# Two-layer modulated feed-forward and gated-attention step with float32 split matmuls

A Trainium2 kernel in Tile, and a series of changes to it. Each change is traced through the code, then its result is given.

The kernel queues its work as `Job` generators, each with zero or more 1024-column weight chunks, and `step` advances the current generator to its next `yield`. Weights arrive by DMA into a four-slot "raw" ring; ScalarE writes a rounded `hi` copy and VectorE the remainder `lo`, and `mm3` adds three products in PSUM. The attention function interleaves phases for 24 head-and-row units with `fill` steps, which draw on the queued q/k, gate and branch jobs; a column job's evac runs in the step that opens the next job. Most tags, among them "qf", "kf", "QA" and "sc", have one slot, while "t" has four. The instructions are issued under `tc.manual_schedule()`, and Tile supplies the semaphores and gives a slot on once every access to the old tile is done.

## The inputs

The reference program's inputs, by name, type and shape:

~~~text
x_prompt: float32 [1, 128, 1024]
x_sample: float32 [1, 256, 1024]
cache_k: float32 [1, 2, 128, 8, 128]
cache_v: float32 [1, 2, 128, 8, 128]
c: float32 [1, 1024]
c_ctx: float32 [1024]
w_mod: float32 [2, 1024, 9216]
b_mod: float32 [2, 9216]
g_norm: float32 [2, 3, 1024]
ffn1_w13: float32 [2, 1024, 5632]
ffn1_w2: float32 [2, 2816, 1024]
w_in: float32 [2, 1024, 7168]
sgu_gain: float32 [2, 1024]
w_spatial: float32 [2, 4, 128, 128]
b_spatial: float32 [2, 4, 128]
lam: float32 [2, 4, 64]
subln_gain: float32 [2, 128]
w_branch_a: float32 [2, 1024, 1024]
w_branch_b: float32 [2, 1024, 1024]
w_out: float32 [2, 1024, 1024]
ffn2_w13: float32 [2, 1024, 5632]
ffn2_w2: float32 [2, 2816, 1024]
g_final: float32 [1024]
~~~

## The kernel

This version passes the check below.

~~~python
import math
from contextlib import ExitStack
import concourse.bass as bass
import concourse.tile as tile
from concourse import mybir
from concourse.masks import make_identity
from concourse._compat import with_exitstack
F32 = mybir.dt.float32
F32R = mybir.dt.float32r
AF = mybir.ActivationFunctionType
ALU = mybir.AluOpType
AX = mybir.AxisListType
P = 128
D = 1024
KD = 8
NT = 384
DEPTH = 2
NFF = 22
NH = 8
GRID_W = 64
EPS = 1e-6
SWAP16 = [(i + 16) % 32 for i in range(32)]
RAW_BUFS = 4
PER_HEAD = 27
LO_LAG = 3
ORDER = [(c[0], int(c[1:])) for c in "S0 B0 F1 E0 T1 F2 C0 F3 O2 F2 P1 F1 X2".split()]
W_BUFS = 4
SH1, SC1, GT1, SH2, SC2, GT2, SH3, SC3, GT3 = range(9)
TOK = ((1, 0, 256), (0, 256, 384))
CTXS = slice(256, 384)
LATS = slice(0, 256)
@with_exitstack
def hybrid_step(
    ctx: ExitStack,
    tc: tile.TileContext,
    a: dict,
):
    nc = tc.nc
    T, V, S, G = nc.tensor, nc.vector, nc.scalar, nc.gpsimd
    cp = ctx.enter_context(tc.tile_pool(name="cp", bufs=1))
    sp = ctx.enter_context(tc.tile_pool(name="sp", bufs=1))
    pp = ctx.enter_context(tc.tile_pool(name="pp", bufs=1, space=bass.MemoryType.PSUM))
    def ps_mm():
        return pp.tile([P, 512], F32, tag="mm", name="mm", bufs=4)
    def tmp(w=NT):
        return sp.tile([P, w], F32, tag="t", name="t", bufs=4)
    def tiny(w, tag="y"):
        return sp.tile([P, w], F32, tag=tag, name=tag, bufs=6)
    ident = cp.tile([P, P], F32, name="ident")
    ones = cp.tile([P, P], F32, name="ones")
    epst = cp.tile([P, 1], F32, name="epst")
    nhalf = cp.tile([P, 4], F32, name="nhalf")
    cos_t = cp.tile([P, 256], F32, name="cos_t")
    sin_t = cp.tile([P, 256], F32, name="sin_t")
    cond = cp.tile([P, KD, 2], F32, name="cond")
    scond = cp.tile([P, KD, 32], F32, name="scond")
    bmod = cp.tile([P, DEPTH, 9, KD], F32, name="bmod")
    gnorm = cp.tile([P, DEPTH, 3, KD], F32, name="gnorm")
    sgain = cp.tile([P, DEPTH, KD], F32, name="sgain")
    sublng = cp.tile([P, DEPTH], F32, name="sublng")
    gfin = cp.tile([P, KD], F32, name="gfin")
    neglam = cp.tile([P, DEPTH], F32, name="neglam")
    modT = cp.tile([P, DEPTH, 9, KD, 2], F32, name="modT")
    amod = cp.tile([P, 3, KD, 2], F32, name="amod")
    x = cp.tile([P, KD, NT], F32, name="x")
    h_hi = cp.tile([P, KD, NT], F32R, name="h_hi")
    h_lo = cp.tile([P, KD, NT], F32R, name="h_lo")
    def slot(i, shape, dt=F32):
        return sp.tile(shape, dt, tag=f"S{i}", name=f"S{i}")
    jobs = []
    chunks = []
    events = []
    class Job:
        def __init__(self, keys, gen, mods=(), pre=None):
            self.first = len(chunks)
            chunks.extend(keys)
            self.n = len(keys)
            self.gen = gen
            self.mods = mods
            jobs.append(self)
    raw_of = {}
    split_of = {}
    st = {"loaded": 0, "done": 0, "split": 0, "job": 0, "cur": None}
    order = []
    gone = set()
    def plan_order():
        seen = set()
        upto = 0
        def see(key):
            if key not in seen:
                seen.add(key)
                order.append(key)
        for j in jobs:
            for m in j.mods:
                see(m)
            if j.n:
                lim = min(len(chunks), j.first + max(j.n, 1) + W_BUFS - 1)
                if j.n > W_BUFS:
                    lim = min(len(chunks), j.first + W_BUFS)
                while upto < lim:
                    see(chunks[upto][:-1])
                    upto += 1
                while upto < min(len(chunks), j.first + j.n + W_BUFS - 1):
                    see(chunks[upto][:-1])
                    upto += 1
    def dram_of(key):
        ap = a[key[0]]
        for i in key[1:]:
            ap = ap[i]
        return ap
    def load_next():
        while st["loaded"] < len(order) and st["loaded"] < st["done"] + RAW_BUFS:
            key = order[st["loaded"]]
            t = sp.tile([P, 2048], F32, tag="raw", name="raw", bufs=RAW_BUFS)
            nc.sync.dma_start(out=t, in_=dram_of(key))
            raw_of[key] = t
            st["loaded"] += 1
    def pair_done(key):
        del raw_of[key]
        gone.add(key)
        while st["done"] < st["loaded"] and order[st["done"]] in gone:
            st["done"] += 1
        load_next()
    later = []
    def defer(fn, n):
        later.append([n, fn])
    def run_later(n=1):
        for e in later:
            e[0] -= n
        while later and later[0][0] <= 0:
            later.pop(0)[1]()
    def split_upto(c):
        c = min(c, len(chunks) - 1)
        while st["split"] <= c:
            i = st["split"]
            key = chunks[i]
            half = key[-1]
            raw = raw_of[key[:-1]][:, half * 1024:(half + 1) * 1024]
            hi = sp.tile([P, 1024], F32R, tag="whi", name="whi", bufs=W_BUFS)
            lo = sp.tile([P, 1024], F32R, tag="wlo", name="wlo", bufs=W_BUFS)
            S.activation(out=hi, in_=raw, func=AF.Copy)
            def low(hi=hi, lo=lo, raw=raw, key=key, half=half):
                V.tensor_tensor(out=lo, in0=raw, in1=hi.bitcast(F32), op=ALU.subtract)
                if half == 1:
                    pair_done(key[:-1])
            defer(low, LO_LAG)
            split_of[i] = (hi, lo)
            st["split"] += 1
    def w_get(c):
        if c >= st["split"] - 1:
            split_upto(c)
            run_later(99)
        split_upto(c + W_BUFS - 1)
        return split_of.pop(c)
    bg = []
    def run_bg(n=1):
        for _ in range(n):
            if bg:
                bg.pop(0)()
    def step():
        while True:
            if st["cur"] is None:
                if st["job"] >= len(jobs):
                    return False
                j = jobs[st["job"]]
                st["job"] += 1
                st["cur"] = j.gen(j.first)
                if j.n:
                    run_bg(1)
            try:
                next(st["cur"])
                run_later()
                return True
            except StopIteration:
                st["cur"] = None
    def fill(n):
        for _ in range(n):
            if not step():
                return
    def run_until(job_index):
        while st["job"] < job_index or (st["job"] == job_index and st["cur"] is not None):
            if not step():
                return
    def mm3(ps, w_hi, w_lo, r_hi, r_lo, first, last):
        T.matmul(ps, lhsT=w_hi, rhs=r_hi, start=first, stop=False)
        T.matmul(ps, lhsT=w_lo, rhs=r_hi, start=False, stop=False)
        T.matmul(ps, lhsT=w_hi, rhs=r_lo, start=False, stop=last)
    def col_job(key, rhs, evac):
        def gen(c):
            hi, lo = w_get(c)
            ps = ps_mm()
            r_hi, r_lo = rhs()
            for kt in range(KD):
                sl = slice(kt * P, (kt + 1) * P)
                mm3(ps[:, :NT], hi[:, sl], lo[:, sl], r_hi[:, kt, :], r_lo[:, kt, :], kt == 0, kt == KD - 1)
                yield
            evac(ps[:, :NT])
        Job([key], gen)
    def group_job(keys, rhs, evacs, make):
        def gen(c):
            n = len(keys)
            split_upto(c + n - 1)
            run_later(99)
            ws = [split_of.pop(c + i) for i in range(n)]
            pss = [ps_mm() for _ in range(n)]
            r_hi, r_lo = rhs()
            for kt in range(KD):
                for k2 in range(2):
                    make(kt + k2)
                if kt == KD - 2:
                    split_upto(c + W_BUFS - 1)
                    run_later(99)
                sl = slice(kt * P, (kt + 1) * P)
                for (hi, lo), ps in zip(ws, pss):
                    mm3(ps[:, :NT], hi[:, sl], lo[:, sl], r_hi[:, kt, :], r_lo[:, kt, :], kt == 0, kt == KD - 1)
                    yield
            for ps, e in zip(pss, evacs):
                e(ps[:, :NT])
        Job(keys, gen)
    def tokmajor_job(keys, lhs, evac, mods=None):
        state = {}
        def mk(i):
            def gen(c):
                hi, lo = w_get(c)
                if i == 0:
                    state["ps"] = [ps_mm() for _ in range(3)]
                l_hi, l_lo = lhs()
                for k2 in range(2):
                    kt = 2 * i + k2
                    sl = slice(k2 * 512, (k2 + 1) * 512)
                    for j in range(3):
                        ts_ = slice(j * P, (j + 1) * P)
                        ps = state["ps"][j]
                        first, last = kt == 0, kt == KD - 1
                        T.matmul(ps, lhsT=l_hi[:, kt, ts_], rhs=hi[:, sl], start=first, stop=False)
                        T.matmul(ps, lhsT=l_hi[:, kt, ts_], rhs=lo[:, sl], start=False, stop=False)
                        T.matmul(ps, lhsT=l_lo[:, kt, ts_], rhs=hi[:, sl], start=False, stop=last)
                        if j == 0:
                            yield
                        elif j == 1:
                            yield
                        else:
                            yield
                            yield
                if i == 3:
                    for j in range(3):
                        evac(j, state["ps"][j])
            return gen
        for i in range(4):
            Job([keys[i]], mk(i))
            if mods:
                mods.put()
    def split_act(dst_hi, dst_lo, src, lag=1):
        S.activation(out=dst_hi, in_=src, func=AF.Copy)
        def low():
            V.tensor_tensor(out=dst_lo, in0=src, in1=dst_hi.bitcast(F32), op=ALU.subtract)
        if lag:
            defer(low, lag)
        else:
            low()
    def mod_keys(l, pc):
        return [("w_mod", l, pc, j) for j in range(4)]
    def mod_finish(l, pc):
        if pc in (SC1, SC2, SC3):
            i = pc // 3
            V.scalar_tensor_tensor(
                out=amod[:, i], in0=modT[:, l, pc], scalar=1.0,
                in1=gnorm[:, l, i, :].unsqueeze(2).to_broadcast([P, KD, 2]), op0=ALU.add, op1=ALU.mult)
        elif pc in (GT1, GT2, GT3):
            V.tensor_scalar(out=modT[:, l, pc], in0=modT[:, l, pc], scalar1=0.5, scalar2=None, op0=ALU.mult)
    def mod_piece(l, pc):
        big = pp.tile([P, 2, 512], F32, tag="sc", name="sc")
        ps = big[:, 0, :256]
        for j in range(4):
            key = ("w_mod", l, pc, j)
            raw = raw_of[key]
            for k2 in range(2):
                kt = 2 * j + k2
                for c in range(4):
                    T.matmul(
                        ps[32 * c:32 * c + 32, :],
                        lhsT=scond[:, kt, :],
                        rhs=raw[:, k2 * 1024 + c * 256:k2 * 1024 + (c + 1) * 256],
                        start=kt == 0, stop=kt == KD - 1,
                        tile_position=(0, 32 * c),
                    )
            pair_done(key)
            yield
        m = tmp(256)
        S.activation(out=m, in_=ps, func=AF.Copy)
        yield
        tp = big[:, 1, :256].rearrange("p (f c n) -> p f c n", f=2, c=4)
        for f in range(2):
            T.transpose(out=big[:, 1, f * P:(f + 1) * P], in_=m[:, f * P:(f + 1) * P], identity=ident)
        dst = modT[:, l, pc].rearrange("p (c f) n -> p c f n", f=2)
        b = bmod[:, l, pc].rearrange("p (c f) -> p c f", f=2)
        for f in range(2):
            V.tensor_tensor(
                out=dst[:, :, f, :], in0=tp[:, f, :, 0:2],
                in1=b[:, :, f:f + 1].to_broadcast([P, 4, 2]), op=ALU.add)
        mod_finish(l, pc)
        yield
    def mod_piece_v(l, pc):
        acc0 = sp.tile([P, 1024], F32, tag="KA", name="acc0")
        acc1 = [sp.tile([P, 512], F32, tag=t, name="acc1") for t in ("KL", "kf")]
        parts = [(0, slice(0, 1024), acc0), (1, slice(0, 512), acc1[0]), (1, slice(512, 1024), acc1[1])]
        for j in range(4):
            key = ("w_mod", l, pc, j)
            raw = raw_of[key]
            for k2 in range(2):
                kt = 2 * j + k2
                for n, cols, acc in parts:
                    src = raw[:, k2 * 1024 + cols.start:k2 * 1024 + cols.stop]
                    s = scond[:, kt, n:n + 1]
                    if kt == 0:
                        V.tensor_scalar(out=acc, in0=src, scalar1=s, scalar2=None, op0=ALU.mult)
                    else:
                        V.scalar_tensor_tensor(
                            out=acc, in0=src, scalar=s, in1=acc, op0=ALU.mult, op1=ALU.add)
                if k2 == 1:
                    pair_done(key)
                yield
        big = pp.tile([P, 2, 512], F32, tag="sc", name="sc")
        srcs = [acc0[:, 0:512], acc0[:, 512:1024], acc1[0], acc1[1]]
        for g in range(4):
            T.matmul(
                big[32 * g:32 * g + 32, 0, :], lhsT=ones[:, 0:32], rhs=srcs[g], start=True, stop=True,
                tile_position=(0, 32 * g))
        ms = [tmp(256), tmp(256)]
        for f in range(2):
            S.activation(out=ms[f], in_=big[:, 0, f * 256:(f + 1) * 256], func=AF.Copy)
        yield
        for b in range(4):
            T.transpose(
                out=big[:, 1, b * P:(b + 1) * P], in_=ms[b // 2][:, (b % 2) * P:(b % 2 + 1) * P], identity=ident)
        tp = big[:, 1, :].rearrange("p (b n f x) -> p n f b x", b=4, n=2, f=2)
        dst = modT[:, l, pc].rearrange("p (f b) n -> p f b n", f=2)
        bm = bmod[:, l, pc].rearrange("p (f b) -> p f b", f=2)
        for n in range(2):
            V.tensor_tensor(out=dst[:, :, :, n], in0=tp[:, n, :, :, 0], in1=bm, op=ALU.add)
        mod_finish(l, pc)
        yield
    class Mods:
        def __init__(self, pieces=(), pieces_v=()):
            self.todo = []
            for l, pc in pieces:
                it = [None, mod_piece]
                ks = mod_keys(l, pc)
                for n in range(6):
                    self.todo.append((it, l, pc, ks[n:n + 1]))
            for l, pc in pieces_v:
                it = [None, mod_piece_v]
                ks = mod_keys(l, pc)
                for n in range(10):
                    self.todo.append((it, l, pc, ks[n // 2:n // 2 + 1] if n % 2 == 0 else []))
        def take(self):
            it, l, pc, ks = self.todo.pop(0)
            def go():
                if it[0] is None:
                    it[0] = it[1](l, pc)
                next(it[0])
            return go, ks
        def put(self, n=1):
            for _ in range(n):
                if not self.todo:
                    return
                go, ks = self.take()
                def gen(c, go=go):
                    go()
                    return iter(())
                Job([], gen, mods=ks)
        def rest(self):
            self.put(len(self.todo))
    nst = {}
    def norm_sq(dt):
        if dt == 0:
            nst["acc"] = sp.tile([P, NT], F32, tag="at", name="acc")
            S.activation(out=nst["acc"], in_=x[:, dt, :], func=AF.Square)
            return
        sq = tmp()
        S.activation(out=sq, in_=x[:, dt, :], func=AF.Square)
        if dt < KD - 1:
            V.tensor_tensor(out=nst["acc"], in0=nst["acc"], in1=sq, op=ALU.add)
        else:
            nst["last"] = sq
    def rsqrt(v, w, E):
        r = tiny(w, "yr")
        e = tiny(w, "ye")
        G.tensor_tensor(out=r, in0=v, in1=nhalf[:, 0:w], op=ALU.pow)
        E.tensor_tensor(out=e, in0=v, in1=r, op=ALU.mult)
        if E is G:
            G.tensor_tensor(out=e, in0=e, in1=r, op=ALU.mult)
            G.tensor_scalar(out=e, in0=e, scalar1=-0.5, scalar2=1.5, op0=ALU.mult, op1=ALU.add)
            G.tensor_tensor(out=r, in0=e, in1=r, op=ALU.mult)
        else:
            E.scalar_tensor_tensor(out=e, in0=e, scalar=-0.5, in1=r, op0=ALU.mult, op1=ALU.mult)
            E.scalar_tensor_tensor(out=r, in0=e, scalar=1.5, in1=r, op0=ALU.add, op1=ALU.mult)
        return r
    def norm_stats0():
        nst["st"] = pp.tile([P, 2, 3, 2], F32, tag="ms", name="ms")
        for j in range(3):
            sl = slice(j * P, (j + 1) * P)
            T.matmul(nst["st"][:, 0, j, :], lhsT=nst["acc"][:, sl], rhs=ones[:, 0:2], start=True, stop=True)
        nst["v"] = tiny(3, "yv")
        V.tensor_scalar(
            out=nst["v"], in0=nst["st"][:, 0, :, 0], scalar1=1.0 / D, scalar2=EPS, op0=ALU.mult, op1=ALU.add)
    def norm_stats():
        stt = nst["st"]
        for j in range(3):
            sl = slice(j * P, (j + 1) * P)
            T.matmul(stt[:, 1, j, :], lhsT=nst["last"][:, sl], rhs=ones[:, 0:2], start=True, stop=True)
        v = nst["v"]
        V.scalar_tensor_tensor(
            out=v, in0=stt[:, 1, :, 0], scalar=1.0 / D, in1=v, op0=ALU.mult, op1=ALU.add)
        nst["r"] = rsqrt(v, 3, V)
    def norm_bcast():
        r = nst["r"]
        rb = pp.tile([P, NT], F32, tag="ms", name="ms")
        dg = tmp()
        for j in range(3):
            sl = slice(j * P, (j + 1) * P)
            V.tensor_scalar(out=dg[:, sl], in0=ident, scalar1=r[:, j:j + 1], scalar2=None, op0=ALU.mult)
            T.matmul(rb[:, sl], lhsT=ones, rhs=dg[:, sl], start=True, stop=True)
        nst["rb"] = rb
        nst["made"] = set()
        nst["t"] = {}
    def make_h(l, i, pc_sh):
        def make_t(kt):
            rb = nst["rb"]
            t = tmp()
            for n, s0, s1 in TOK:
                V.scalar_tensor_tensor(
                    out=t[:, s0:s1], in0=x[:, kt, s0:s1], scalar=amod[:, i, kt, n:n + 1],
                    in1=rb[:, s0:s1], op0=ALU.mult, op1=ALU.mult)
            nst["t"][kt] = t
        def make(kt):
            for k2 in range(kt, min(kt + 2, KD)):
                if k2 not in nst["t"]:
                    make_t(k2)
            if kt >= KD or kt in nst["made"]:
                return
            nst["made"].add(kt)
            t = nst["t"][kt]
            bias = modT[:, l, pc_sh, kt, :]
            if kt == 0:
                for n, s0, s1 in TOK:
                    S.activation(
                        out=h_hi[:, kt, s0:s1], in_=t[:, s0:s1], func=AF.Identity, bias=bias[:, n:n + 1])
                for n, s0, s1 in TOK:
                    V.scalar_tensor_tensor(
                        out=h_lo[:, kt, s0:s1], in0=t[:, s0:s1], scalar=bias[:, n:n + 1],
                        in1=h_hi[:, kt, s0:s1].bitcast(F32), op0=ALU.add, op1=ALU.subtract)
            else:
                for n, s0, s1 in TOK:
                    S.activation(out=t[:, s0:s1], in_=t[:, s0:s1], func=AF.Identity, bias=bias[:, n:n + 1])
                split_act(h_hi[:, kt, :], h_lo[:, kt, :], t, 0)
        return make
    def rhs_h():
        return h_hi, h_lo
    def norm_job(make, mods):
        steps = [mods.take() for _ in range(3)]
        def gen(c):
            norm_stats0()
            steps[0][0]()
            norm_stats()
            steps[1][0]()
            steps[2][0]()
            norm_bcast()
            make(0)
            return iter(())
        Job([], gen, mods=[k for _, ks in steps for k in ks])
    def update_x(l, pc, dt, ps):
        for n, s0, s1 in TOK:
            V.scalar_tensor_tensor(
                out=x[:, dt, s0:s1], in0=ps[:, s0:s1], scalar=modT[:, l, pc, dt, n:n + 1],
                in1=x[:, dt, s0:s1], op0=ALU.mult, op1=ALU.add)
        norm_sq(dt)
    def ffn(l, i, w13, w2, mods, first=3):
        g_hi, g_lo = {}, {}
        pc_sh, pc_gt = 3 * i, 3 * i + 2
        def g_tile(f):
            b = f // 8
            if b not in g_hi:
                g_hi[b] = slot(2 * b, [P, 8, NT], F32R)
                g_lo[b] = slot(2 * b + 1, [P, 8, NT], F32R)
            return g_hi[b][:, f % 8, :], g_lo[b][:, f % 8, :]
        s_of = {}
        def gate_evac(f):
            def e(ps):
                s = tmp()
                S.activation(out=s, in_=ps, func=AF.Silu)
                s_of[f] = s
            return e
        def up_evac(f):
            def e(ps):
                s = s_of.pop(f)
                hi, lo = g_tile(f)
                V.tensor_tensor(out=s, in0=s, in1=ps, op=ALU.mult)
                split_act(hi, lo, s)
            return e
        keys, evs = [], []
        for f in range(NFF):
            keys += [(w13, l, f, 0), (w13, l, f, 1)]
            evs += [gate_evac(f), up_evac(f)]
        group_job(keys[:first], rhs_h, evs[:first], make_h(l, i, pc_sh))
        for c in range(first, 2 * NFF):
            col_job(keys[c], rhs_h, evs[c])
            if c == first and l == 0 and i == 0:
                Job([], lambda c: iter_once(small_loads))
            if c % 2 == 0:
                mods.put()
        pst = {}
        def mk(ci):
            def gen(c):
                hi, lo = w_get(c)
                for t in range(8):
                    dt, kt = divmod(ci * 8 + t, NFF)
                    if kt == 0:
                        pst["ps"] = ps_mm()
                    ps = pst["ps"]
                    sl = slice(t * P, (t + 1) * P)
                    a_hi, a_lo = g_tile(kt)
                    mm3(ps[:, :NT], hi[:, sl], lo[:, sl], a_hi, a_lo, kt == 0, kt == NFF - 1)
                    yield
                    if kt == NFF - 1:
                        update_x(l, pc_gt, dt, ps[:, :NT])
            return gen
        for ci in range(NFF):
            Job([(w2, l, ci // 2, ci % 2)], mk(ci))
            mods.put()
        assert not mods.todo
    def mixer(l, mods):
        lam_init = 0.8 - 0.6 * math.exp(-0.3 * l)
        m = {}
        def u_evac(f):
            def e(ps):
                if "u" not in m:
                    m["u"] = slot(0, [P, KD, NT])
                S.activation(out=m["u"][:, f, :], in_=ps, func=AF.Gelu_apprx_tanh)
            return e
        def zv_evac(hf):
            def e(j, ps):
                if "zv" not in m:
                    m["zv"] = slot(1, [P, 3, D])
                    m["ssq"] = tiny(6, "ys")
                z = m["zv"][:, j, hf * 512:(hf + 1) * 512]
                S.activation(out=z, in_=ps, func=AF.Gelu_apprx_tanh)
                S.activation(out=ps, in_=z, func=AF.Square, accum_out=m["ssq"][:, 2 * j + hf:2 * j + hf + 1])
            return e
        def sgu_prep():
            m["ws"] = sp.tile([P, 4, P], F32, tag="e", name="ws", bufs=2)
            nc.sync.dma_start(out=m["ws"], in_=a["w_spatial"][l])
            m["bb"] = sp.tile([P, 4, P], F32, tag="e", name="bb", bufs=2)
            nc.sync.dma_start(out=m["bb"], in_=a["b_spatial"][l].partition_broadcast(P))
        def sgu_norm():
            q = m["ssq"].rearrange("p (j f) -> p j f", f=2)
            v = tiny(3, "yv")
            V.tensor_tensor(out=v, in0=q[:, :, 0], in1=q[:, :, 1], op=ALU.add)
            V.tensor_scalar(out=v, in0=v, scalar1=1.0 / D, scalar2=EPS, op0=ALU.mult, op1=ALU.add)
            m["r"] = rsqrt(v, 3, G)
        def sgu_scale(j):
            V.tensor_scalar(
                out=m["zv"][:, j, :], in0=m["zv"][:, j, :], scalar1=m["r"][:, j:j + 1],
                scalar2=None, op0=ALU.mult)
        def sgu_block(cb):
            def f():
                if "a" not in m:
                    m["a"] = (slot(2, [P, KD, NT], F32R), slot(3, [P, KD, NT], F32R))
                ps = pp.tile([P, 3, P], F32, tag="tp", name="tp")
                g = cb // 2
                for j in range(3):
                    T.matmul(
                        ps[:, j, :], lhsT=m["zv"][:, j, cb * P:(cb + 1) * P], rhs=m["ws"][:, g, :],
                        start=True, stop=True)
                t = tmp()
                V.scalar_tensor_tensor(
                    out=t.rearrange("p (j q) -> p j q", j=3), in0=ps, scalar=sgain[:, l, cb:cb + 1],
                    in1=m["bb"][:, g:g + 1, :].to_broadcast([P, 3, P]), op0=ALU.mult, op1=ALU.add)
                V.tensor_tensor(out=t, in0=t, in1=m["u"][:, cb, :], op=ALU.mult)
                split_act(m["a"][0][:, cb, :], m["a"][1][:, cb, :], t)
            return f
        def flush_bg():
            while bg:
                run_bg(1)
            run_later(99)
        qf, kf, qa, ka, kl, vc = {}, {}, {}, {}, {}, {}
        def rope(lat):
            sw = tmp(256)
            V.stream_shuffle(out=sw, in_=lat, mask=SWAP16)
            V.tensor_tensor(out=sw, in0=sw, in1=sin_t, op=ALU.mult)
            V.tensor_tensor(out=lat, in0=lat, in1=cos_t, op=ALU.mult)
            V.tensor_tensor(out=lat, in0=lat, in1=sw, op=ALU.add)
        def q_evac(h):
            def e(ps):
                qf[h] = sp.tile([P, NT], F32, tag="qf", name="qf")
                S.activation(out=qf[h], in_=ps, func=AF.Copy)
                rope(qf[h][:, LATS])
            return e
        def k_evac(h):
            def e(ps):
                t = sp.tile([P, 512], F32, tag="kf", name="kf")
                nc.sync.dma_start(out=t[:, 0:P], in_=a["cache_k"][l, h])
                S.activation(out=t[:, P:512], in_=ps, func=AF.Copy)
                nc.sync.dma_start(out=a["new_k"][l, h], in_=t[:, 384:512])
                rope(t[:, P:384])
                kf[h] = t
                if h == 0:
                    build(0)
            return e
        def build(h):
            q, k = qf.pop(h), kf.pop(h)
            qa[h] = sp.tile([P, 2, NT], F32R, tag="QA", name="QA")
            ka[h] = sp.tile([P, 2, 512], F32R, tag="KA", name="KA")
            kl[h] = sp.tile([P, 512], F32R, tag="KL", name="KL")
            lower, upper = slice(0, 64), slice(64, 128)
            for i, own, oth in ((0, lower, upper), (1, upper, lower)):
                S.activation(out=qa[h][own, i, :], in_=q[own, :], func=AF.Copy)
                V.tensor_copy(out=ka[h][own, i, :], in_=k[own, :])
                S.activation(out=ka[h][oth, i, :], in_=k[own, :], func=AF.Copy)
                V.tensor_tensor(
                    out=qa[h][oth, i, :], in0=q[own, :], in1=qa[h][own, i, :].bitcast(F32), op=ALU.subtract)
                V.tensor_tensor(
                    out=kl[h][own, :], in0=k[own, :], in1=ka[h][own, i, :].bitcast(F32), op=ALU.subtract)
            vc[h] = sp.tile([P, P], F32, tag="vc", name="vc", bufs=2)
            nc.sync.dma_start(out=vc[h], in_=a["cache_v"][l, h])
        def v_evac(hf):
            def e(j, ps):
                if "v" not in m:
                    m["v"] = slot(1, [P, 3, D])
                sl = slice(hf * 512, (hf + 1) * 512)
                if j == 1:
                    V.tensor_copy(out=m["v"][:, j, sl], in_=ps)
                else:
                    S.activation(out=m["v"][:, j, sl], in_=ps, func=AF.Copy)
                if j == 2:
                    nc.sync.dma_start(out=a["new_v"][l][:, sl], in_=m["v"][:, 2, sl])
            return e
        tg = {}
        def gate_evac(which, f):
            def e(ps):
                if which == 0:
                    if "ma" not in m:
                        m["ma"] = slot(0, [P, KD, NT])
                    t = m["ma"][:, f, :]
                else:
                    if f % 2 == 0:
                        tg["t"] = sp.tile([P, 2, NT], F32, tag="QA", name="tg")
                    t = tg["t"][:, f % 2, :]
                S.activation(out=t, in_=ps, func=AF.Tanh, scale=0.5)
            return e
        def a_rhs():
            flush_bg()
            return m["a"]
        def a_evac(f):
            def e(ps):
                V.scalar_tensor_tensor(
                    out=m["ma"][:, f, :], in0=m["ma"][:, f, :], scalar=1.0, in1=ps, op0=ALU.add, op1=ALU.mult)
            return e
        def b_evac(f):
            def e(ps):
                if "mg" not in m:
                    m["mg"] = (slot(2, [P, KD, NT], F32R), slot(3, [P, KD, NT], F32R))
                t = tg["t"][:, f % 2, :]
                V.scalar_tensor_tensor(out=t, in0=t, scalar=1.0, in1=ps, op0=ALU.add, op1=ALU.mult)
                V.tensor_tensor(out=t, in0=t, in1=m["ma"][:, f, :], op=ALU.add)
                split_act(m["mg"][0][:, f, :], m["mg"][1][:, f, :], t)
            return e
        def wk(pair, half):
            return ("w_in", l, pair, half)
        prep = lambda: sgu_prep()
        Job([], lambda c: iter_once(prep))
        group_job([wk(0, 0), wk(0, 1), wk(1, 0)], rhs_h, [u_evac(f) for f in range(3)], make_h(l, 1, SH2))
        def push_sgu():
            bg.append(sgu_norm)
            bg.append(lambda: (sgu_scale(0), sgu_scale(1)))
            bg.append(lambda: (sgu_scale(2), sgu_block(0)()))
            for cb in range(1, KD):
                bg.append(sgu_block(cb))
        col_job(wk(1, 1), rhs_h, u_evac(3))
        tokmajor_job([wk(4, 0), wk(4, 1), wk(5, 0), wk(5, 1)], rhs_h, zv_evac(0), mods)
        tokmajor_job([wk(6, 0), wk(6, 1), wk(7, 0), wk(7, 1)], rhs_h, zv_evac(1), mods)
        Job([], lambda c: iter_once(push_sgu))
        for f in range(4, 8):
            col_job(wk(f // 2, f % 2), rhs_h, u_evac(f))
            mods.put()
        col_job(wk(8, 0), rhs_h, q_evac(0))
        mods.put()
        col_job(wk(8, 1), rhs_h, k_evac(0))
        vk = [wk(16 + i // 2, i % 2) for i in range(8)]
        tokmajor_job(vk[:4], rhs_h, lambda j, ps: (flush_bg() if j == 0 else None, v_evac(0)(j, ps)))
        tokmajor_job(vk[4:], rhs_h, v_evac(1))
        mods.rest()
        att_start = len(jobs)
        side = []
        for f in range(0, KD, 2):
            side += [("ga", f), ("ga", f + 1), ("ba", f), ("ba", f + 1)]
        pos, hq = 0, 1
        qk_job = {}
        while side or hq < NH:
            if hq < NH and (not side or pos + 8 > PER_HEAD * hq - 31):
                col_job(wk(8 + hq, 0), rhs_h, q_evac(hq))
                col_job(wk(8 + hq, 1), rhs_h, k_evac(hq))
                qk_job[hq] = len(jobs)
                hq += 1
                pos += 16
            else:
                kind, f = side.pop(0)
                if kind == "ga":
                    col_job(wk(20 + f // 2, f % 2), rhs_h, gate_evac(0, f))
                else:
                    col_job(("w_branch_a", l, f // 2, f % 2), a_rhs, a_evac(f))
                pos += 8
        att_end = len(jobs)
        def rhs_b():
            return m["b"]
        def rhs_m():
            return m["mg"]
        for f in range(0, KD, 2):
            for d in range(2):
                col_job(wk(24 + f // 2, d), rhs_h, gate_evac(1, f + d))
            for d in range(2):
                col_job(("w_branch_b", l, f // 2, d), rhs_b, b_evac(f + d))
        for f in range(KD):
            col_job(("w_out", l, f // 2, f % 2), rhs_m, lambda ps, f=f: update_x(l, GT2, f, ps))
        units = [(h, j) for h in range(NH) for j in range(3)]
        us = {}
        def phase_s(n):
            h, j = units[n]
            keys = slice(0, 384) if j < 2 else slice(384, 512)
            nk = keys.stop - keys.start
            sc = pp.tile([P, 2, 512], F32, tag="sc", name="sc")
            js = slice(j * P, (j + 1) * P)
            for i in range(2):
                rows = slice(i * 64, (i + 1) * 64)
                T.matmul(sc[:, i, 0:nk], lhsT=qa[h][:, i, js], rhs=ka[h][:, i, keys], start=True, stop=False)
                T.matmul(sc[:, i, 0:nk], lhsT=qa[h][rows, i, js], rhs=kl[h][rows, keys], start=False, stop=True)
            mx = tiny(2, "ym")
            V.tensor_reduce(out=mx, in_=sc[:, :, 0:nk], op=ALU.max, axis=AX.X)
            V.tensor_scalar(out=mx, in0=mx, scalar1=-0.125, scalar2=None, op0=ALU.mult)
            us[n] = dict(sc=sc, mx=mx, nk=nk)
        def phase_e(n):
            u = us[n]
            sc, mx, nk = u["sc"], u["mx"], u["nk"]
            e = sp.tile([P, 2, NT], F32, tag="e", name="e", bufs=2)
            z = tiny(2, "yz")
            for i in range(2):
                S.activation(
                    out=e[:, i, 0:nk], in_=sc[:, i, 0:nk], func=AF.Exp, scale=0.125,
                    bias=mx[:, i:i + 1], accum_out=z[:, i:i + 1])
            u.update(e=e, z=z)
        def phase_c(n):
            u = us[n]
            e, z, nk = u["e"], u["z"], u["nk"]
            c = tiny(1, "yc")
            V.reciprocal(out=c, in_=z[:, 1:2])
            V.scalar_tensor_tensor(
                out=c, in0=z[:, 0:1], scalar=neglam[:, l:l + 1], in1=c, op0=ALU.mult, op1=ALU.mult)
            V.scalar_tensor_tensor(
                out=e[:, 0, 0:nk], in0=e[:, 1, 0:nk], scalar=c, in1=e[:, 0, 0:nk], op0=ALU.mult, op1=ALU.add)
        def phase_t(n):
            u = us[n]
            nk = u["nk"]
            tp = pp.tile([P, NT], F32, tag="tp", name="tp")
            for b in range(nk // P):
                sl = slice(b * P, (b + 1) * P)
                T.transpose(out=tp[:, sl], in_=u["e"][:, 0, sl], identity=ident)
            at = sp.tile([P, NT], F32, tag="at", name="at", bufs=1)
            S.activation(out=at[:, 0:nk], in_=tp[:, 0:nk], func=AF.Copy)
            u["at"] = at
        def phase_p(n):
            h, j = units[n]
            u = us[n]
            at = u["at"]
            hs = slice(h * P, (h + 1) * P)
            if j == 2:
                vs = [m["v"][:, 2, hs]]
            else:
                vs = [vc[h], m["v"][:, 0, hs], m["v"][:, 1, hs]]
            o = ps_mm()[:, 0:P]
            for b, vv in enumerate(vs):
                T.matmul(o, lhsT=at[:, b * P:(b + 1) * P], rhs=vv, start=b == 0, stop=b == len(vs) - 1)
            junk = tmp(P)
            ms = tiny(1, "yo")
            S.activation(out=junk, in_=o, func=AF.Square, scale=1.0 / math.sqrt(P), accum_out=ms)
            z2 = tiny(1, "y2")
            G.tensor_tensor(out=z2, in0=u["z"][:, 0:1], in1=u["z"][:, 0:1], op=ALU.mult)
            G.tensor_scalar(out=z2, in0=z2, scalar1=EPS, scalar2=None, op0=ALU.mult)
            G.tensor_tensor(out=z2, in0=z2, in1=ms, op=ALU.add)
            u["r"] = rsqrt(z2, 1, G)
            u["o"] = o
        def phase_o(n):
            u = us[n]
            ob = tmp(P)
            S.activation(out=ob, in_=u["o"], func=AF.Copy, scale=u["r"])
            u["ob"] = ob
        def phase_x(n):
            h, j = units[n]
            u = us.pop(n)
            if "b" not in m:
                m["b"] = (slot(4, [P, KD, NT], F32R), slot(5, [P, KD, NT], F32R))
            tp = pp.tile([P, P], F32, tag="ms", name="ms")
            T.transpose(out=tp, in_=u["ob"], identity=ident)
            js = slice(j * P, (j + 1) * P)
            hi, lo = m["b"][0][:, h, js], m["b"][1][:, h, js]
            S.activation(out=hi, in_=tp, func=AF.Copy, scale=sublng[:, l:l + 1])
            V.scalar_tensor_tensor(
                out=lo, in0=tp, scalar=sublng[:, l:l + 1], in1=hi.bitcast(F32), op0=ALU.mult, op1=ALU.subtract)
        def attention():
            nu = len(units)
            for n in range(nu + 3):
                for what, arg in ORDER:
                    if what == "F":
                        fill(arg)
                        continue
                    u = n - arg
                    if not 0 <= u < nu:
                        continue
                    if what == "B":
                        h = units[u][0] + 1
                        if units[u][1] == 2 and h < NH:
                            run_until(qk_job[h])
                            build(h)
                        continue
                    dict(S=phase_s, E=phase_e, C=phase_c, T=phase_t, P=phase_p, O=phase_o, X=phase_x)[what](u)
            run_until(att_end)
        return att_start, attention
    def iter_once(f):
        f()
        return iter(())
    def small_loads():
        for t, n in ((sgain, "sgu_gain"), (sublng, "subln_gain"), (gfin, "g_final"), (cos_t, "cos"), (sin_t, "sin")):
            nc.sync.dma_start(out=t, in_=a[n])
        lamb = sp.tile([P, DEPTH, 4, 64], F32, tag="e", name="lamb", bufs=2)
        nc.sync.dma_start(out=lamb.rearrange("p l r d -> p (l r d)"), in_=a["lam"].partition_broadcast(P))
        lp = tmp(256).rearrange("p (l r d) -> p l r d", l=2, r=2)
        lv = lamb.rearrange("p l (r two) d -> p l r two d", two=2)
        V.tensor_tensor(out=lp, in0=lv[:, :, :, 0, :], in1=lv[:, :, :, 1, :], op=ALU.mult)
        le = tiny(4, "yl")
        le3 = le.rearrange("p (l r) -> p l r", l=2)
        V.tensor_reduce(out=le3, in_=lp, op=ALU.add, axis=AX.X)
        S.activation(out=le, in_=le, func=AF.Exp)
        V.tensor_tensor(out=neglam, in0=le3[:, :, 1], in1=le3[:, :, 0], op=ALU.subtract)
        for l in range(DEPTH):
            lam_init = 0.8 - 0.6 * math.exp(-0.3 * l)
            V.tensor_scalar(out=neglam[:, l:l + 1], in0=neglam[:, l:l + 1], scalar1=-lam_init, scalar2=None, op0=ALU.add)
            V.tensor_scalar(out=sublng[:, l:l + 1], in0=sublng[:, l:l + 1], scalar1=1.0 - lam_init, scalar2=None, op0=ALU.mult)
    def start_job():
        def gen(c):
            n = 0
            for pc in (SC1, SH1):
                for _ in mod_piece(0, pc):
                    n += 1
                    if n == 6:
                        norm_stats0()
                        norm_stats()
                    if n == 8:
                        norm_bcast()
                    if n == 9:
                        split_upto(1)
                        run_later(99)
            make_h(0, 0, SH1)(0)
            yield
        Job([], gen, mods=mod_keys(0, SC1) + mod_keys(0, SH1))
    start_job()
    marks = []
    ffn(0, 0, "ffn1_w13", "ffn1_w2", Mods((), [(0, p) for p in (GT1, SC2, SH2, SC3)]), first=2)
    mods = Mods([(0, GT2), (0, SH3)])
    norm_job(make_h(0, 1, SH2), mods)
    marks.append(mixer(0, mods))
    mods = Mods([(0, GT3)], [(1, SC1), (1, SH1)])
    norm_job(make_h(0, 2, SH3), mods)
    ffn(0, 2, "ffn2_w13", "ffn2_w2", mods)
    mods = Mods([(1, GT1)], [(1, p) for p in (SC2, SH2, SC3)])
    norm_job(make_h(1, 0, SH1), mods)
    ffn(1, 0, "ffn1_w13", "ffn1_w2", mods)
    mods = Mods([(1, GT2), (1, SH3)])
    norm_job(make_h(1, 1, SH2), mods)
    marks.append(mixer(1, mods))
    mods = Mods([(1, GT3)])
    norm_job(make_h(1, 2, SH3), mods)
    ffn(1, 2, "ffn2_w13", "ffn2_w2", mods)
    plan_order()
    order.insert(7, order.pop(8))
    with tc.manual_schedule():
        make_identity(nc, ident)
        V.memset(ones, 1.0)
        V.memset(nhalf, -0.5)
        V.memset(scond, 0.0)
        nc.scalar.dma_start(out=cond, in_=a["cond"])
        load_next()
        for kt in range(0, KD, 4):
            nc.sync.dma_start(out=x[:, kt:kt + 4, :], in_=a["x"][:, kt:kt + 4, :])
        S.activation(out=scond[:, :, 0:2], in_=cond, func=AF.Silu)
        for t, n in ((bmod, "b_mod"), (gnorm, "g_norm")):
            nc.scalar.dma_start(out=t, in_=a[n])
        for dt in range(KD):
            norm_sq(dt)
        for start, att in marks:
            run_until(start)
            att()
        while step():
            pass
        run_later(99)
        norm_stats0()
        norm_stats()
        norm_bcast()
        y = slot(0, [P, KD, NT])
        for dt in range(KD):
            V.scalar_tensor_tensor(
                out=y[:, dt, :], in0=x[:, dt, :], scalar=gfin[:, dt:dt + 1], in1=nst["rb"],
                op0=ALU.mult, op1=ALU.mult)
            nc.sync.dma_start(out=a["y"][:, dt, :], in_=y[:, dt, :])
def _cols(w, n0, n):
    L = w.shape[0]
    t = w[:, :, n0:n0 + n].reshape(L, 8, 128, n // 256, 2, 128)
    return t.transpose(0, 3, 2, 4, 1, 5).reshape(L, n // 256, 128, 2048)
def _rows(w, n0):
    L = w.shape[0]
    t = w[:, :, n0:n0 + 1024].reshape(L, 2, 4, 128, 2, 512)
    return t.transpose(0, 4, 1, 3, 2, 5).reshape(L, 4, 128, 2048)
def kernel(**inputs):
    import numpy as np
    import concourse.bacc as _bacc
    import concourse.tile as _tile
    from concourse import mybir as _mybir
    from concourse.bass_utils import run_bass_kernel_spmd as _run
    i = {k: np.asarray(v) for k, v in inputs.items()}
    c = np.ascontiguousarray
    L = DEPTH
    arr = {}
    xa = np.concatenate([i["x_sample"][0], i["x_prompt"][0]], axis=0)
    arr["x"] = xa.T.reshape(8, 128, 384).transpose(1, 0, 2)
    arr["cond"] = np.stack([i["c_ctx"], i["c"][0]], axis=1).reshape(8, 128, 2).transpose(1, 0, 2)
    arr["w_mod"] = i["w_mod"].reshape(L, 4, 2, 128, 9, 1024).transpose(0, 4, 1, 3, 2, 5).reshape(L, 9, 4, 128, 2048)
    arr["b_mod"] = i["b_mod"].reshape(L, 9, 8, 128).transpose(3, 0, 1, 2)
    arr["g_norm"] = i["g_norm"].reshape(L, 3, 8, 128).transpose(3, 0, 1, 2)
    for n in ("ffn1", "ffn2"):
        w = i[n + "_w13"].reshape(L, 8, 128, 2, 22, 128)
        arr[n + "_w13"] = w.transpose(0, 4, 2, 3, 1, 5).reshape(L, 22, 128, 2048)
        w = i[n + "_w2"].reshape(L, 22, 128, 8, 128).transpose(0, 3, 1, 2, 4).reshape(L, 11, 16, 128, 128)
        arr[n + "_w2"] = w.transpose(0, 1, 3, 2, 4).reshape(L, 11, 128, 2048)
    w = i["w_in"]
    qk = w[:, :, 2048:4096].reshape(L, 8, 128, 2, 8, 128).transpose(0, 4, 2, 3, 1, 5).reshape(L, 8, 128, 2048)
    arr["w_in"] = np.concatenate(
        [_cols(w, 0, 1024), _rows(w, 1024), qk, _rows(w, 4096), _cols(w, 5120, 1024), _cols(w, 6144, 1024)], axis=1)
    for n in ("w_branch_a", "w_branch_b", "w_out"):
        arr[n] = _cols(i[n], 0, 1024)
    arr["sgu_gain"] = i["sgu_gain"].reshape(L, 8, 128).transpose(2, 0, 1)
    arr["w_spatial"] = i["w_spatial"].transpose(0, 3, 1, 2)
    arr["b_spatial"] = i["b_spatial"].reshape(L, 4, 128)
    arr["lam"] = i["lam"].reshape(L * 4 * 64)
    arr["subln_gain"] = i["subln_gain"].T
    arr["g_final"] = i["g_final"].reshape(8, 128).T
    arr["cache_k"] = i["cache_k"][0].transpose(0, 2, 3, 1)
    arr["cache_v"] = i["cache_v"][0].transpose(0, 2, 1, 3)
    n = np.arange(256)
    row, col = (n // GRID_W).astype(np.float32), (n % GRID_W).astype(np.float32)
    fr = np.float32(10000.0) ** (-np.arange(0, 32, 2, dtype=np.float32) / np.float32(32))
    p = np.arange(128)
    ang = np.where(((p % 64) < 32)[:, None], row[None, :], col[None, :]) * fr[p % 16][:, None]
    arr["cos"] = np.cos(ang).astype(np.float32)
    arr["sin"] = (np.where((p % 32) < 16, -1.0, 1.0)[:, None] * np.sin(ang)).astype(np.float32)
    outs = {"y": (128, 8, 384), "new_k": (L, 8, 128, 128), "new_v": (L, 128, 1024)}
    nc = _bacc.Bacc("TRN2", target_bir_lowering=False, num_devices=1)
    arrays, aps = {}, {}
    for k, v in arr.items():
        arrays[f"in_{k}"] = c(v)
        aps[k] = nc.dram_tensor(f"in_{k}", v.shape, _mybir.dt.float32, kind="ExternalInput").ap()
    for k, s in outs.items():
        aps[k] = nc.dram_tensor(f"out_{k}", s, _mybir.dt.float32, kind="ExternalOutput").ap()
    with _tile.TileContext(nc) as tc:
        hybrid_step(tc, aps)
    r = _run(nc, [arrays], core_ids=[0])
    o = {k: r.results[0][f"out_{k}"] for k in outs}
    y = o["y"].transpose(2, 1, 0).reshape(384, 1024)
    new_k = o["new_k"].transpose(0, 3, 1, 2)[None]
    new_v = o["new_v"].reshape(1, L, 128, 8, 128)
    return c(y[256:])[None], c(y[:256])[None], c(new_k), c(new_v)
~~~

## The check

Each version is built for the chip and then run in the instruction-level simulator with its race detector on. The run must end, and the outputs must be finite and agree with the reference within bounds. A version can fail by a data race (a PSUM bank conflict among them), a semaphore race, a deadlock, NaN or inf, wrong values, a read of memory that it has not written, or a refusal by the build. The simulator fills memory that was never written with NaN and refuses most reads of bytes that still belong to an earlier tile. Tile gives a tile its slot at its first write; tiles of one tag take their slots in the order in which the code first writes them, while other ready work may be reordered; a deadlock over slots is found when the kernel is built.

## Change 1, to the kernel above

This one passes the check and is taken as given; a later change starts from it.

~~~diff
--- before.py
+++ after.py
@@ -217,6 +217,84 @@
             for ps, e in zip(pss, evacs):
                 e(ps[:, :NT])
         Job(keys, gen)
+    def start_group(keys, rhs, evacs, make):
+        q_keys = [[("w_mod0", n, q) for n in range(2)] for q in range(4)]
+        late = {}
+        def products(q):
+            big = pp.tile([P, 2, 512], F32, tag="sc", name="sc")
+            ms = []
+            for n in range(2):
+                raw = raw_of[q_keys[q][n]]
+                ps = big[:, 0, n * 256:(n + 1) * 256]
+                for kk in range(2):
+                    for g in range(4):
+                        kt = 2 * g + kk
+                        T.matmul(
+                            ps[32 * g:32 * g + 32, :], lhsT=scond[:, kt, :], rhs=raw[:, kt * 256:(kt + 1) * 256],
+                            start=kk == 0, stop=kk == 1, tile_position=(0, 32 * g))
+                if q in (0, 3):
+                    pair_done(q_keys[q][n])
+            for n in range(2):
+                t = tmp(256)
+                S.activation(out=t, in_=big[:, 0, n * 256:(n + 1) * 256], func=AF.Copy)
+                ms.append(t)
+            late[q] = (big, ms)
+        def finish(q):
+            big, ms = late.pop(q)
+            dts = slice(2 * q, 2 * q + 2)
+            for n, pc in enumerate((SC1, SH1)):
+                for f in range(2):
+                    T.transpose(
+                        out=big[:, 1, n * 256 + f * P:n * 256 + (f + 1) * P], in_=ms[n][:, f * P:(f + 1) * P],
+                        identity=ident)
+                t = tiny(4, "yq").rearrange("p (f n) -> p f n", f=2)
+                V.tensor_reduce(
+                    out=t, in_=big[:, 1, n * 256:(n + 1) * 256].rearrange("p (f g x) -> p f x g", f=2, g=4)[:, :, 0:2, :],
+                    op=ALU.add, axis=AX.X)
+                V.tensor_tensor(
+                    out=modT[:, 0, pc, dts, :], in0=t,
+                    in1=bmod[:, 0, pc, dts].unsqueeze(2).to_broadcast([P, 2, 2]), op=ALU.add)
+                if n == 0:
+                    V.scalar_tensor_tensor(
+                        out=amod[:, 0, dts, :], in0=modT[:, 0, pc, dts, :], scalar=1.0,
+                        in1=gnorm[:, 0, 0, dts].unsqueeze(2).to_broadcast([P, 2, 2]), op0=ALU.add, op1=ALU.mult)
+        def gen(c):
+            n = len(keys)
+            norm_stats0()
+            norm_stats()
+            split_upto(c + 1)
+            products(0)
+            norm_bcast()
+            run_later(99)
+            finish(0)
+            make(0, 1)
+            make(1, 1)
+            split_upto(c + n - 1)
+            run_later(99)
+            ws = [split_of.pop(c + i) for i in range(n)]
+            pss = [ps_mm() for _ in range(n)]
+            r_hi, r_lo = rhs()
+            for q in range(4):
+                seq = [(i, kt) for kt in (2 * q, 2 * q + 1) for i in range(n)]
+                if q == 3:
+                    seq = [(i, kt) for i in range(n) for kt in (6, 7)]
+                for e, (i, kt) in enumerate(seq):
+                    if q < 3 and e == 1:
+                        products(q + 1)
+                    if q < 3 and e == 3:
+                        finish(q + 1)
+                        make(2 * q + 2, 1)
+                        make(2 * q + 3, 1)
+                    sl = slice(kt * P, (kt + 1) * P)
+                    hi, lo = ws[i]
+                    mm3(pss[i][:, :NT], hi[:, sl], lo[:, sl], r_hi[:, kt, :], r_lo[:, kt, :], kt == 0, kt == KD - 1)
+                    if kt == KD - 1:
+                        evacs[i](pss[i][:, :NT])
+                        if i == 0:
+                            split_upto(c + n)
+                    yield
+        pairs = [keys[0][:-1], keys[2][:-1]]
+        Job(keys, gen, mods=q_keys[0] + pairs + q_keys[3])
     def tokmajor_job(keys, lhs, evac, mods=None):
         state = {}
         def mk(i):
@@ -433,8 +511,8 @@
                     out=t[:, s0:s1], in0=x[:, kt, s0:s1], scalar=amod[:, i, kt, n:n + 1],
                     in1=rb[:, s0:s1], op0=ALU.mult, op1=ALU.mult)
             nst["t"][kt] = t
-        def make(kt):
-            for k2 in range(kt, min(kt + 2, KD)):
+        def make(kt, ahead=2):
+            for k2 in range(kt, min(kt + ahead, KD)):
                 if k2 not in nst["t"]:
                     make_t(k2)
             if kt >= KD or kt in nst["made"]:
~~~

## Change 2, to the kernel above

~~~diff
--- before.py
+++ after.py
@@ -22,8 +22,6 @@
 SWAP16 = [(i + 16) % 32 for i in range(32)]
 RAW_BUFS = 4
 PER_HEAD = 27
-LO_LAG = 3
-ORDER = [(c[0], int(c[1:])) for c in "S0 B0 F1 E0 T1 F2 C0 F3 O2 F2 P1 F1 X2".split()]
 W_BUFS = 4
 SH1, SC1, GT1, SH2, SC2, GT2, SH3, SC3, GT3 = range(9)
 TOK = ((1, 0, 256), (0, 256, 384))
@@ -121,14 +119,6 @@
         while st["done"] < st["loaded"] and order[st["done"]] in gone:
             st["done"] += 1
         load_next()
-    later = []
-    def defer(fn, n):
-        later.append([n, fn])
-    def run_later(n=1):
-        for e in later:
-            e[0] -= n
-        while later and later[0][0] <= 0:
-            later.pop(0)[1]()
     def split_upto(c):
         c = min(c, len(chunks) - 1)
         while st["split"] <= c:
@@ -139,17 +129,12 @@
             hi = sp.tile([P, 1024], F32R, tag="whi", name="whi", bufs=W_BUFS)
             lo = sp.tile([P, 1024], F32R, tag="wlo", name="wlo", bufs=W_BUFS)
             S.activation(out=hi, in_=raw, func=AF.Copy)
-            def low(hi=hi, lo=lo, raw=raw, key=key, half=half):
-                V.tensor_tensor(out=lo, in0=raw, in1=hi.bitcast(F32), op=ALU.subtract)
-                if half == 1:
-                    pair_done(key[:-1])
-            defer(low, LO_LAG)
+            V.tensor_tensor(out=lo, in0=raw, in1=hi.bitcast(F32), op=ALU.subtract)
             split_of[i] = (hi, lo)
             st["split"] += 1
+            if half == 1:
+                pair_done(key[:-1])
     def w_get(c):
-        if c >= st["split"] - 1:
-            split_upto(c)
-            run_later(99)
         split_upto(c + W_BUFS - 1)
         return split_of.pop(c)
     bg = []
@@ -169,7 +154,6 @@
                     run_bg(1)
             try:
                 next(st["cur"])
-                run_later()
                 return True
             except StopIteration:
                 st["cur"] = None
@@ -200,7 +184,6 @@
         def gen(c):
             n = len(keys)
             split_upto(c + n - 1)
-            run_later(99)
             ws = [split_of.pop(c + i) for i in range(n)]
             pss = [ps_mm() for _ in range(n)]
             r_hi, r_lo = rhs()
@@ -209,7 +192,6 @@
                     make(kt + k2)
                 if kt == KD - 2:
                     split_upto(c + W_BUFS - 1)
-                    run_later(99)
                 sl = slice(kt * P, (kt + 1) * P)
                 for (hi, lo), ps in zip(ws, pss):
                     mm3(ps[:, :NT], hi[:, sl], lo[:, sl], r_hi[:, kt, :], r_lo[:, kt, :], kt == 0, kt == KD - 1)
@@ -250,14 +232,9 @@
             Job([keys[i]], mk(i))
             if mods:
                 mods.put()
-    def split_act(dst_hi, dst_lo, src, lag=1):
+    def split_act(dst_hi, dst_lo, src):
         S.activation(out=dst_hi, in_=src, func=AF.Copy)
-        def low():
-            V.tensor_tensor(out=dst_lo, in0=src, in1=dst_hi.bitcast(F32), op=ALU.subtract)
-        if lag:
-            defer(low, lag)
-        else:
-            low()
+        V.tensor_tensor(out=dst_lo, in0=src, in1=dst_hi.bitcast(F32), op=ALU.subtract)
     def mod_keys(l, pc):
         return [("w_mod", l, pc, j) for j in range(4)]
     def mod_finish(l, pc):
@@ -453,7 +430,7 @@
             else:
                 for n, s0, s1 in TOK:
                     S.activation(out=t[:, s0:s1], in_=t[:, s0:s1], func=AF.Identity, bias=bias[:, n:n + 1])
-                split_act(h_hi[:, kt, :], h_lo[:, kt, :], t, 0)
+                split_act(h_hi[:, kt, :], h_lo[:, kt, :], t)
         return make
     def rhs_h():
         return h_hi, h_lo
@@ -582,7 +559,6 @@
         def flush_bg():
             while bg:
                 run_bg(1)
-            run_later(99)
         qf, kf, qa, ka, kl, vc = {}, {}, {}, {}, {}, {}
         def rope(lat):
             sw = tmp(256)
@@ -737,17 +713,13 @@
             mx = tiny(2, "ym")
             V.tensor_reduce(out=mx, in_=sc[:, :, 0:nk], op=ALU.max, axis=AX.X)
             V.tensor_scalar(out=mx, in0=mx, scalar1=-0.125, scalar2=None, op0=ALU.mult)
-            us[n] = dict(sc=sc, mx=mx, nk=nk)
-        def phase_e(n):
-            u = us[n]
-            sc, mx, nk = u["sc"], u["mx"], u["nk"]
             e = sp.tile([P, 2, NT], F32, tag="e", name="e", bufs=2)
             z = tiny(2, "yz")
             for i in range(2):
                 S.activation(
                     out=e[:, i, 0:nk], in_=sc[:, i, 0:nk], func=AF.Exp, scale=0.125,
                     bias=mx[:, i:i + 1], accum_out=z[:, i:i + 1])
-            u.update(e=e, z=z)
+            us[n] = dict(e=e, z=z, nk=nk)
         def phase_c(n):
             u = us[n]
             e, z, nk = u["e"], u["z"], u["nk"]
@@ -807,21 +779,26 @@
                 out=lo, in0=tp, scalar=sublng[:, l:l + 1], in1=hi.bitcast(F32), op0=ALU.mult, op1=ALU.subtract)
         def attention():
             nu = len(units)
-            for n in range(nu + 3):
-                for what, arg in ORDER:
-                    if what == "F":
-                        fill(arg)
-                        continue
-                    u = n - arg
-                    if not 0 <= u < nu:
-                        continue
-                    if what == "B":
-                        h = units[u][0] + 1
-                        if units[u][1] == 2 and h < NH:
-                            run_until(qk_job[h])
-                            build(h)
-                        continue
-                    dict(S=phase_s, E=phase_e, C=phase_c, T=phase_t, P=phase_p, O=phase_o, X=phase_x)[what](u)
+            for n in range(nu + 2):
+                if n < nu:
+                    phase_s(n)
+                if 1 <= n <= nu:
+                    phase_t(n - 1)
+                if n >= 2:
+                    phase_o(n - 2)
+                if n < nu and units[n][1] == 2 and units[n][0] + 1 < NH:
+                    h = units[n][0] + 1
+                    run_until(qk_job[h])
+                    build(h)
+                fill(4)
+                if n < nu:
+                    phase_c(n)
+                fill(3)
+                if n >= 2:
+                    phase_x(n - 2)
+                if 1 <= n <= nu:
+                    phase_p(n - 1)
+                fill(2)
             run_until(att_end)
         return att_start, attention
     def iter_once(f):
@@ -857,7 +834,6 @@
                         norm_bcast()
                     if n == 9:
                         split_upto(1)
-                        run_later(99)
             make_h(0, 0, SH1)(0)
             yield
         Job([], gen, mods=mod_keys(0, SC1) + mod_keys(0, SH1))
@@ -900,7 +876,6 @@
             att()
         while step():
             pass
-        run_later(99)
         norm_stats0()
         norm_stats()
         norm_bcast()
~~~

The change removes the deferral queue, issues each low-part subtraction and pair_done at once, folds phase_e into phase_s, and replaces ORDER with a fixed phase sequence in attention. Two things are to be checked: whether ob keeps its "t" slot from phase_o to phase_x across run_until, build and the fills, and whether every lo is written before its matmuls and every raw is released only after both halves are read.

`phase_o` writes `ob` and `phase_x` reads it in the same iteration. Heads 1 to 7 start at pos 0, 16, 48, 72, 104, 128 and 152, so their `k_evac` calls run in steps 17, 33, 65, 89, 121, 145 and 169. Before the matching builds 19, 46, 73, 100, 127, 154 and 181 steps have run, so `run_until` adds none, and `build` takes no "t" tile. Job ends lie eight steps apart; `fill(4)` and `fill(3)` therefore cross at most one evac, whose only "t" tile is `sw` in `rope`. `ob` and `sw` hold two of four slots.

`split_upto` issues the `hi` activation and the `lo` subtraction before `split_of[i] = (hi, lo)`, and matmuls take both from `split_of.pop`, so Tile orders them behind the writes. `w_get(c)` keeps chunks c to c + 3 in the four slots; chunk c - 1 already has its matmuls issued. Half 0 of a pair is queued before half 1, and `pair_done` follows half 1, so all four reads of a `raw` precede the load that reuses its slot.

Verdict: it passes the check.

Result: the version passed the check.

## Change 3, on top of change 2

~~~diff
--- before.py
+++ after.py
@@ -21,7 +21,6 @@
 EPS = 1e-6
 SWAP16 = [(i + 16) % 32 for i in range(32)]
 RAW_BUFS = 4
-PER_HEAD = 27
 W_BUFS = 4
 SH1, SC1, GT1, SH2, SC2, GT2, SH3, SC3, GT3 = range(9)
 TOK = ((1, 0, 256), (0, 256, 384))
@@ -669,23 +668,25 @@
         att_start = len(jobs)
         side = []
         for f in range(0, KD, 2):
-            side += [("ga", f), ("ga", f + 1), ("ba", f), ("ba", f + 1)]
+            side.append(("ga", f))
+            side.append(("ba", f))
+        PER = 27
         pos, hq = 0, 1
         qk_job = {}
         while side or hq < NH:
-            if hq < NH and (not side or pos + 8 > PER_HEAD * hq - 31):
+            if hq < NH and (not side or pos + 32 > PER * hq - 14):
                 col_job(wk(8 + hq, 0), rhs_h, q_evac(hq))
                 col_job(wk(8 + hq, 1), rhs_h, k_evac(hq))
                 qk_job[hq] = len(jobs)
                 hq += 1
-                pos += 16
             else:
                 kind, f = side.pop(0)
-                if kind == "ga":
-                    col_job(wk(20 + f // 2, f % 2), rhs_h, gate_evac(0, f))
-                else:
-                    col_job(("w_branch_a", l, f // 2, f % 2), a_rhs, a_evac(f))
-                pos += 8
+                for d in range(2):
+                    if kind == "ga":
+                        col_job(wk(20 + f // 2, d), rhs_h, gate_evac(0, f + d))
+                    else:
+                        col_job(("w_branch_a", l, f // 2, d), a_rhs, a_evac(f + d))
+            pos += 16
         att_end = len(jobs)
         def rhs_b():
             return m["b"]
~~~

The change queues the gate and branch-a jobs of the attention section in pairs, and places each head's q/k jobs by a new pacing test counted in sixteens. Two things are to be checked: whether build(h) is always issued before q_evac(h + 1) writes the single "qf" slot, and whether gate_evac writes each column of m["ma"] before a_evac reads it.

Under `pos + 32 > PER * hq - 14` heads 1 and 2 start at pos 0 and 16, the first gate pair at 32, head 3 at 48 and head 4 at 64, since 96 exceeds 94. A column job yields eight times and its evac runs in the step that opens the next job, so `q_evac(4)` runs in step 73. `run_until(start)` spills one step into the section and each iteration fills nine: 1 + 8 × 9 = 73 steps precede `build(3)` at n = 8. `q_evac(4)` is issued first.

Its `S.activation(out=qf[h], ...)` needs the one "qf" slot, held by head 3. That slot frees only after `build(3)` reads `q`, and those activations stand behind it on ScalarE, whose instructions `tc.manual_schedule()` keeps in the written order. The first DMA of `k_evac(4)` likewise needs the one "kf" slot, held until `build(3)` reads `k`.

Each gate pair is queued before its branch-a pair, so `m["ma"]` is written before it is read. The circle over "qf" cannot move.

Verdict: it deadlocks.

Result: the version deadlocked.

~~~text
DeadlockException: Deadlock detected!
Tile qf_4344 (needed by I-4345, InstActivation from kernel.py::571) is waiting for a slot of tag 'qf' (without tag= or offset=, a tile's tag is its name) of pool 'sp' (bufs=1); all of that tag's slots are held by qf_4198.
Tile kf_4441 (needed by I-4442, InstDMACopy from kernel.py::577) is waiting for a slot of tag 'kf' (without tag= or offset=, a tile's tag is its name) of pool 'sp' (bufs=1); all of that tag's slots are held by kf_4278.
If the tiles on a line above must be live at the same time, raise bufs= for their tag or give some of them another tag.
  line 947, in kernel: with _tile.TileContext(nc) as tc:
~~~

## Change 4, on top of change 1

~~~diff
--- before.py
+++ after.py
@@ -520,7 +520,7 @@
             nst["made"].add(kt)
             t = nst["t"][kt]
             bias = modT[:, l, pc_sh, kt, :]
-            if kt == 0:
+            if kt == 0 or ahead == 1:
                 for n, s0, s1 in TOK:
                     S.activation(
                         out=h_hi[:, kt, s0:s1], in_=t[:, s0:s1], func=AF.Identity, bias=bias[:, n:n + 1])
@@ -542,8 +542,8 @@
             steps[0][0]()
             norm_stats()
             steps[1][0]()
+            norm_bcast()
             steps[2][0]()
-            norm_bcast()
             make(0)
             return iter(())
         Job([], gen, mods=[k for _, ks in steps for k in ks])
@@ -580,11 +580,11 @@
         for f in range(NFF):
             keys += [(w13, l, f, 0), (w13, l, f, 1)]
             evs += [gate_evac(f), up_evac(f)]
-        group_job(keys[:first], rhs_h, evs[:first], make_h(l, i, pc_sh))
+        (start_group if first == 4 else group_job)(keys[:first], rhs_h, evs[:first], make_h(l, i, pc_sh))
         for c in range(first, 2 * NFF):
             col_job(keys[c], rhs_h, evs[c])
-            if c == first and l == 0 and i == 0:
-                Job([], lambda c: iter_once(small_loads))
+            if l == 0 and i == 0 and c in (first, first + 4):
+                Job([], lambda c, f=small_loads if c == first else lambdas: iter_once(f))
             if c % 2 == 0:
                 mods.put()
         pst = {}
@@ -683,7 +683,7 @@
                 rope(t[:, P:384])
                 kf[h] = t
                 if h == 0:
-                    build(0)
+                    bg.append(lambda: build(0))
             return e
         def build(h):
             q, k = qf.pop(h), kf.pop(h)
@@ -775,7 +775,7 @@
         pos, hq = 0, 1
         qk_job = {}
         while side or hq < NH:
-            if hq < NH and (not side or pos + 8 > PER_HEAD * hq - 31):
+            if hq < NH and (not side or pos + 8 > PER_HEAD * hq - 28):
                 col_job(wk(8 + hq, 0), rhs_h, q_evac(hq))
                 col_job(wk(8 + hq, 1), rhs_h, k_evac(hq))
                 qk_job[hq] = len(jobs)
@@ -910,6 +910,9 @@
             nc.sync.dma_start(out=t, in_=a[n])
         lamb = sp.tile([P, DEPTH, 4, 64], F32, tag="e", name="lamb", bufs=2)
         nc.sync.dma_start(out=lamb.rearrange("p l r d -> p (l r d)"), in_=a["lam"].partition_broadcast(P))
+        nst["lamb"] = lamb
+    def lambdas():
+        lamb = nst.pop("lamb")
         lp = tmp(256).rearrange("p (l r d) -> p l r d", l=2, r=2)
         lv = lamb.rearrange("p l (r two) d -> p l r two d", two=2)
         V.tensor_tensor(out=lp, in0=lv[:, :, :, 0, :], in1=lv[:, :, :, 1, :], op=ALU.mult)
@@ -922,52 +925,38 @@
             lam_init = 0.8 - 0.6 * math.exp(-0.3 * l)
             V.tensor_scalar(out=neglam[:, l:l + 1], in0=neglam[:, l:l + 1], scalar1=-lam_init, scalar2=None, op0=ALU.add)
             V.tensor_scalar(out=sublng[:, l:l + 1], in0=sublng[:, l:l + 1], scalar1=1.0 - lam_init, scalar2=None, op0=ALU.mult)
-    def start_job():
-        def gen(c):
-            n = 0
-            for pc in (SC1, SH1):
-                for _ in mod_piece(0, pc):
-                    n += 1
-                    if n == 6:
-                        norm_stats0()
-                        norm_stats()
-                    if n == 8:
-                        norm_bcast()
-                    if n == 9:
-                        split_upto(1)
-                        run_later(99)
-            make_h(0, 0, SH1)(0)
-            yield
-        Job([], gen, mods=mod_keys(0, SC1) + mod_keys(0, SH1))
-    start_job()
     marks = []
-    ffn(0, 0, "ffn1_w13", "ffn1_w2", Mods((), [(0, p) for p in (GT1, SC2, SH2, SC3)]), first=2)
+    ffn(0, 0, "ffn1_w13", "ffn1_w2", Mods((), [(0, p) for p in (GT1, SC2, SH2, SC3)]), first=4)
     mods = Mods([(0, GT2), (0, SH3)])
     norm_job(make_h(0, 1, SH2), mods)
     marks.append(mixer(0, mods))
-    mods = Mods([(0, GT3)], [(1, SC1), (1, SH1)])
+    mods = Mods([(0, GT3)], [(1, SC1), (1, SH1), (1, SC2)])
     norm_job(make_h(0, 2, SH3), mods)
     ffn(0, 2, "ffn2_w13", "ffn2_w2", mods)
-    mods = Mods([(1, GT1)], [(1, p) for p in (SC2, SH2, SC3)])
+    mods = Mods([(1, GT1)], [(1, p) for p in (SH2, SC3, SH3)])
     norm_job(make_h(1, 0, SH1), mods)
     ffn(1, 0, "ffn1_w13", "ffn1_w2", mods)
-    mods = Mods([(1, GT2), (1, SH3)])
+    mods = Mods([(1, GT2)])
     norm_job(make_h(1, 1, SH2), mods)
     marks.append(mixer(1, mods))
     mods = Mods([(1, GT3)])
     norm_job(make_h(1, 2, SH3), mods)
     ffn(1, 2, "ffn2_w13", "ffn2_w2", mods)
     plan_order()
-    order.insert(7, order.pop(8))
     with tc.manual_schedule():
         make_identity(nc, ident)
         V.memset(ones, 1.0)
         V.memset(nhalf, -0.5)
         V.memset(scond, 0.0)
         nc.scalar.dma_start(out=cond, in_=a["cond"])
+        for kt in range(0, KD, 2):
+            nc.sync.dma_start(out=x[:, kt:kt + 2, :], in_=a["x"][:, kt:kt + 2, :])
         load_next()
-        for kt in range(0, KD, 4):
-            nc.sync.dma_start(out=x[:, kt:kt + 4, :], in_=a["x"][:, kt:kt + 4, :])
+        for e in range(4):
+            t = slot(2 + e, [P, 2048])
+            key = ("w_mod0", e % 2, 1 + e // 2)
+            nc.sync.dma_start(out=t, in_=dram_of(key))
+            raw_of[key] = t
         S.activation(out=scond[:, :, 0:2], in_=cond, func=AF.Silu)
         for t, n in ((bmod, "b_mod"), (gnorm, "g_norm")):
             nc.scalar.dma_start(out=t, in_=a[n])
@@ -1010,6 +999,7 @@
     arr["x"] = xa.T.reshape(8, 128, 384).transpose(1, 0, 2)
     arr["cond"] = np.stack([i["c_ctx"], i["c"][0]], axis=1).reshape(8, 128, 2).transpose(1, 0, 2)
     arr["w_mod"] = i["w_mod"].reshape(L, 4, 2, 128, 9, 1024).transpose(0, 4, 1, 3, 2, 5).reshape(L, 9, 4, 128, 2048)
+    arr["w_mod0"] = i["w_mod"][0, :, 0:2048].reshape(8, 128, 2, 4, 256)[:, :, ::-1].transpose(2, 3, 1, 0, 4).reshape(2, 4, 128, 2048)
     arr["b_mod"] = i["b_mod"].reshape(L, 9, 8, 128).transpose(3, 0, 1, 2)
     arr["g_norm"] = i["g_norm"].reshape(L, 3, 8, 128).transpose(3, 0, 1, 2)
     for n in ("ffn1", "ffn2"):
~~~

The change replaces start_job with start_group fed by a new w_mod0 array, partly staged in slots S2 to S5, and moves several modulation, lambda, build(0) and norm_bcast steps. Two things are to be checked: whether start_group finishes each modT and amod slice before make reads it and frees "sc" before the next products, and whether amod[:, 1] keeps layer 0's values until mixer(0) has used them.

`start_group` issues `finish(0)`, then `make(0, 1)` and `make(1, 1)`. For q below 3 it issues `products(q + 1)` at e == 1, `finish(q + 1)` at e == 3, then `make` for 2q + 2 and 2q + 3. `finish(q)` fills `modT` and `amod` for `slice(2 * q, 2 * q + 2)`, and `ahead` of 1 limits `make_t` to its own kt, so every `make` reads slices already written. The "sc" tag has one slot; the last read of a `big` is the second `V.tensor_reduce` of its `finish`. Each later `products` is issued behind that read, so the slot comes free.

`amod[:, 1]` is written by `mod_finish` for SC2. Layer 0's readers are `make(0)` in `norm_job` and the first `group_job` of `mixer(0)`, whose loop makes the remaining seven kt. The piece (1, SC2) belongs to the `Mods` made after `mixer(0)`, so its jobs are queued behind those readers, and `step` takes jobs in order. Of its 36 entries `norm_job` takes 3, and the 42 puts of `ffn(0, 2, ...)` cover the other 33.

Verdict: it passes the check.

Result: the version passed the check.
